# Feed-forward down stage, first layer-norm and u-projection order, and the store of the latent RMS factors

A Trainium2 kernel in Tile, reviewed for correctness before it was run.

## The reference

~~~python
import math
import jax, jax.numpy as jnp
from jax import lax
import numpy as np
D_MODEL = 1024
BATCH = 1
SEQ = 1024
DEPTH = 1
PLE_DIM = 256
MLA_HEADS = 8
QK_NOPE = 64
QK_ROPE = 32
V_HEAD = 64
Q_LORA = 384
KV_LORA = 256
ROPE_THETA = 10000.0
Q_BLOCK = 128
SSM_WIDTH = 512
SSM_GROUP = 16
SSM_GROUPS = SSM_WIDTH // SSM_GROUP
SSM_STATE = 64
DT_MIN = 1e-3
DT_MAX = 1e-1
D_FF = 2816
LN_EPS = 1e-5
RMS_EPS = 1e-6
ALPHA = (2.0 * DEPTH) ** 0.25
BETA = (8.0 * DEPTH) ** -0.25
MLA_WIDTH = MLA_HEADS * V_HEAD
SPLIT_POINTS = (Q_LORA,
                Q_LORA + KV_LORA,
                Q_LORA + KV_LORA + QK_ROPE,
                Q_LORA + KV_LORA + QK_ROPE + SSM_WIDTH,
                Q_LORA + KV_LORA + QK_ROPE + SSM_WIDTH + D_MODEL)
IN_COLS = Q_LORA + KV_LORA + QK_ROPE + SSM_WIDTH + 2 * D_MODEL
kernel_name = "hybrid_mla_s5_macaron_deepnorm_encoder"
def layer_norm(x, g, b):
    xf = x.astype(jnp.float32)
    mu = jnp.mean(xf, axis=-1, keepdims=True)
    var = jnp.mean(jnp.square(xf - mu), axis=-1, keepdims=True)
    y = (xf - mu) * lax.rsqrt(var + LN_EPS)
    return (y * g.astype(jnp.float32) + b.astype(jnp.float32)).astype(x.dtype)
def rms_norm(x, g):
    xf = x.astype(jnp.float32)
    y = xf * lax.rsqrt(jnp.mean(jnp.square(xf), axis=-1, keepdims=True) + RMS_EPS)
    return (y * g.astype(jnp.float32)).astype(x.dtype)
def swiglu(x, w1, w3, w2):
    return (jax.nn.silu(x @ w1) * (x @ w3)) @ w2
def rope_tables(seq_len, dtype):
    pos = jnp.arange(seq_len, dtype=jnp.float32)
    inv_freq = ROPE_THETA ** (-jnp.arange(0, QK_ROPE, 2, dtype=jnp.float32) / QK_ROPE)
    ang = pos[:, None] * inv_freq[None, :]
    return jnp.cos(ang).astype(dtype), jnp.sin(ang).astype(dtype)
def apply_rope(x, cos, sin):
    half = x.shape[-1] // 2
    x1, x2 = x[..., :half], x[..., half:]
    return jnp.concatenate([x1 * cos - x2 * sin, x2 * cos + x1 * sin], axis=-1)
def mla_attention(q_lat, kv_lat, k_rope, q_norm_g, kv_norm_g, w_uq, w_uk, w_uv):
    B, S, _ = q_lat.shape
    cos, sin = rope_tables(S, q_lat.dtype)
    c_q = rms_norm(q_lat, q_norm_g)
    q = jnp.einsum('bsr,rhd->bshd', c_q, w_uq)
    q_nope = q[..., :QK_NOPE]
    q_rope = apply_rope(q[..., QK_NOPE:], cos[:, None, :], sin[:, None, :])
    c_kv = rms_norm(kv_lat, kv_norm_g)
    k_nope = jnp.einsum('bsr,rhd->bshd', c_kv, w_uk)
    v = jnp.einsum('bsr,rhd->bshd', c_kv, w_uv)
    k_rope = apply_rope(k_rope, cos, sin)
    scale = (QK_NOPE + QK_ROPE) ** -0.5
    n_blk = S // Q_BLOCK
    qn_blk = q_nope.reshape(B, n_blk, Q_BLOCK, MLA_HEADS, QK_NOPE).transpose(1, 0, 2, 3, 4)
    qr_blk = q_rope.reshape(B, n_blk, Q_BLOCK, MLA_HEADS, QK_ROPE).transpose(1, 0, 2, 3, 4)
    def attend(blk):
        qn, qr = blk
        s = (jnp.einsum('bqhd,bkhd->bhqk', qn, k_nope)
             + jnp.einsum('bqhd,bkd->bhqk', qr, k_rope))
        pr = jax.nn.softmax(s.astype(jnp.float32) * scale, axis=-1).astype(v.dtype)
        return jnp.einsum('bhqk,bkhd->bqhd', pr, v)
    o = lax.map(attend, (qn_blk, qr_blk))
    return o.transpose(1, 0, 2, 3, 4).reshape(B, S, MLA_WIDTH)
def _ssm_combine(left, right):
    a_l, b_l = left
    a_r, b_r = right
    return a_r * a_l, a_r * b_l + b_r
def s5_direction(u, lam_re, lam_im, log_dt, b_re, b_im, c_re, c_im, reverse):
    S = u.shape[1]
    f32 = jnp.float32
    lam = lax.complex(lam_re.astype(f32), lam_im.astype(f32))
    dt = jnp.exp(log_dt.astype(f32))[:, None]
    lam_bar = jnp.exp(lam * dt)
    b = lax.complex(b_re.astype(f32), b_im.astype(f32))
    b_bar = ((lam_bar - 1.0) / lam)[..., None] * b
    bu = jnp.einsum('bsgc,gpc->sbgp', u.astype(jnp.complex64), b_bar)
    a = jnp.broadcast_to(lam_bar[None, None], (S, 1) + lam_bar.shape)
    _, xs = lax.associative_scan(_ssm_combine, (a, bu), reverse=reverse, axis=0)
    c = lax.complex(c_re.astype(f32), c_im.astype(f32))
    return jnp.einsum('sbgp,gcp->bsgc', xs, c).real
def s5_branch(u, f_params, b_params, d_skip, w_glu):
    B, S, _ = u.shape
    ug = u.astype(jnp.float32).reshape(B, S, SSM_GROUPS, SSM_GROUP)
    y = (s5_direction(ug, *f_params, reverse=False)
         + s5_direction(ug, *b_params, reverse=True)
         + d_skip.astype(jnp.float32) * ug)
    y = y.reshape(B, S, SSM_WIDTH).astype(u.dtype)
    z = jax.nn.gelu(y)
    return z * jax.nn.sigmoid(z @ w_glu)
def setup_inputs(seed: int = 0) -> dict:
    key = jax.random.key(seed)
    ks = iter(jax.random.split(key, 64))
    f32 = jnp.float32
    L, D, G, P, C = DEPTH, D_MODEL, SSM_GROUPS, SSM_STATE, SSM_GROUP
    def nrm(shape, scale):
        return jax.random.normal(next(ks), shape, f32) * scale
    def gain(n):
        return 1.0 + nrm((L, n), 0.02)
    def bias(n):
        return nrm((L, n), 0.02)
    def ssm_dir():
        lam_re = -0.5 + nrm((L, G, P), 0.01)
        lam_im = math.pi * jnp.arange(P, dtype=f32) + nrm((L, G, P), 0.01)
        log_dt = jax.random.uniform(next(ks), (L, G), f32, math.log(DT_MIN), math.log(DT_MAX))
        b_re = nrm((L, G, P, C), (2.0 * C) ** -0.5)
        b_im = nrm((L, G, P, C), (2.0 * C) ** -0.5)
        c_re = nrm((L, G, C, P), (2.0 * P) ** -0.5)
        c_im = nrm((L, G, C, P), (2.0 * P) ** -0.5)
        return lam_re, lam_im, log_dt, b_re, b_im, c_re, c_im
    x = nrm((BATCH, SEQ, D), 1.0)
    p = nrm((DEPTH, BATCH, SEQ, PLE_DIM), 1.0)
    ffn1_w1 = nrm((L, D, D_FF), D ** -0.5)
    ffn1_w3 = nrm((L, D, D_FF), D ** -0.5)
    ffn1_w2 = nrm((L, D_FF, D), BETA * D_FF ** -0.5)
    ln1_g, ln1_b = gain(D), bias(D)
    w_in = nrm((L, D, IN_COLS), D ** -0.5)
    q_norm_g = gain(Q_LORA)
    kv_norm_g = gain(KV_LORA)
    w_uq = nrm((L, Q_LORA, MLA_HEADS, QK_NOPE + QK_ROPE), Q_LORA ** -0.5)
    w_uk = nrm((L, KV_LORA, MLA_HEADS, QK_NOPE), KV_LORA ** -0.5)
    w_uv = nrm((L, KV_LORA, MLA_HEADS, V_HEAD), BETA * KV_LORA ** -0.5)
    w_o_attn = nrm((L, MLA_WIDTH, D), BETA * MLA_WIDTH ** -0.5)
    (ssm_lam_re_f, ssm_lam_im_f, ssm_log_dt_f, ssm_b_re_f, ssm_b_im_f,
     ssm_c_re_f, ssm_c_im_f) = ssm_dir()
    (ssm_lam_re_b, ssm_lam_im_b, ssm_log_dt_b, ssm_b_re_b, ssm_b_im_b,
     ssm_c_re_b, ssm_c_im_b) = ssm_dir()
    ssm_d = nrm((L, G, C), 1.0)
    w_glu = nrm((L, SSM_WIDTH, SSM_WIDTH), SSM_WIDTH ** -0.5)
    w_o_ssm = nrm((L, SSM_WIDTH, D), BETA * SSM_WIDTH ** -0.5)
    w_out = nrm((L, D, D), BETA * D ** -0.5)
    ln2_g, ln2_b = gain(D), bias(D)
    ffn2_w1 = nrm((L, D, D_FF), D ** -0.5)
    ffn2_w3 = nrm((L, D, D_FF), D ** -0.5)
    ffn2_w2 = nrm((L, D_FF, D), BETA * D_FF ** -0.5)
    ln3_g, ln3_b = gain(D), bias(D)
    ple_w_proj = nrm((L, PLE_DIM, D), BETA * PLE_DIM ** -0.5)
    ple_w_gate = nrm((L, D, D), D ** -0.5)
    ln4_g, ln4_b = gain(D), bias(D)
    return {
        "x": x, "p": p,
        "ffn1_w1": ffn1_w1, "ffn1_w3": ffn1_w3, "ffn1_w2": ffn1_w2,
        "ln1_g": ln1_g, "ln1_b": ln1_b,
        "w_in": w_in, "q_norm_g": q_norm_g, "kv_norm_g": kv_norm_g,
        "w_uq": w_uq, "w_uk": w_uk, "w_uv": w_uv, "w_o_attn": w_o_attn,
        "ssm_lam_re_f": ssm_lam_re_f, "ssm_lam_im_f": ssm_lam_im_f, "ssm_log_dt_f": ssm_log_dt_f,
        "ssm_b_re_f": ssm_b_re_f, "ssm_b_im_f": ssm_b_im_f,
        "ssm_c_re_f": ssm_c_re_f, "ssm_c_im_f": ssm_c_im_f,
        "ssm_lam_re_b": ssm_lam_re_b, "ssm_lam_im_b": ssm_lam_im_b, "ssm_log_dt_b": ssm_log_dt_b,
        "ssm_b_re_b": ssm_b_re_b, "ssm_b_im_b": ssm_b_im_b,
        "ssm_c_re_b": ssm_c_re_b, "ssm_c_im_b": ssm_c_im_b,
        "ssm_d": ssm_d, "w_glu": w_glu, "w_o_ssm": w_o_ssm, "w_out": w_out,
        "ln2_g": ln2_g, "ln2_b": ln2_b,
        "ffn2_w1": ffn2_w1, "ffn2_w3": ffn2_w3, "ffn2_w2": ffn2_w2,
        "ln3_g": ln3_g, "ln3_b": ln3_b,
        "ple_w_proj": ple_w_proj, "ple_w_gate": ple_w_gate,
        "ln4_g": ln4_g, "ln4_b": ln4_b,
    }
def reference(x, p, ffn1_w1, ffn1_w3, ffn1_w2, ln1_g, ln1_b,
              w_in, q_norm_g, kv_norm_g, w_uq, w_uk, w_uv, w_o_attn,
              ssm_lam_re_f, ssm_lam_im_f, ssm_log_dt_f, ssm_b_re_f, ssm_b_im_f,
              ssm_c_re_f, ssm_c_im_f,
              ssm_lam_re_b, ssm_lam_im_b, ssm_log_dt_b, ssm_b_re_b, ssm_b_im_b,
              ssm_c_re_b, ssm_c_im_b,
              ssm_d, w_glu, w_o_ssm, w_out, ln2_g, ln2_b,
              ffn2_w1, ffn2_w3, ffn2_w2, ln3_g, ln3_b,
              ple_w_proj, ple_w_gate, ln4_g, ln4_b):
    for i in range(DEPTH):
        x = layer_norm(ALPHA * x + 0.5 * swiglu(x, ffn1_w1[i], ffn1_w3[i], ffn1_w2[i]),
                       ln1_g[i], ln1_b[i])
        proj = x @ w_in[i]
        q_lat, kv_lat, k_rope, u, g_a, g_b = jnp.split(proj, SPLIT_POINTS, axis=-1)
        y_a = mla_attention(q_lat, kv_lat, k_rope, q_norm_g[i], kv_norm_g[i],
                            w_uq[i], w_uk[i], w_uv[i]) @ w_o_attn[i]
        f_params = (ssm_lam_re_f[i], ssm_lam_im_f[i], ssm_log_dt_f[i],
                    ssm_b_re_f[i], ssm_b_im_f[i], ssm_c_re_f[i], ssm_c_im_f[i])
        b_params = (ssm_lam_re_b[i], ssm_lam_im_b[i], ssm_log_dt_b[i],
                    ssm_b_re_b[i], ssm_b_im_b[i], ssm_c_re_b[i], ssm_c_im_b[i])
        y_b = s5_branch(u, f_params, b_params, ssm_d[i].reshape(SSM_GROUPS, SSM_GROUP),
                        w_glu[i]) @ w_o_ssm[i]
        merged = jax.nn.sigmoid(g_a) * y_a + jax.nn.sigmoid(g_b) * y_b
        x = layer_norm(ALPHA * x + merged @ w_out[i], ln2_g[i], ln2_b[i])
        x = layer_norm(ALPHA * x + 0.5 * swiglu(x, ffn2_w1[i], ffn2_w3[i], ffn2_w2[i]),
                       ln3_g[i], ln3_b[i])
        ple = jax.nn.sigmoid(x @ ple_w_gate[i]) * (p[i] @ ple_w_proj[i])
        x = layer_norm(ALPHA * x + ple, ln4_g[i], ln4_b[i])
    return x
_first_inputs = setup_inputs
def setup_inputs(seed=0):
    import zlib
    import numpy as np
    out = dict(_first_inputs(seed))
    spreads = {}
    factors = {'ln1_g': 2.759,
     'ln1_b': 2.773,
     'q_norm_g': 8.0,
     'kv_norm_g': 8.0,
     'w_uq': 8.0,
     'w_uk': 8.0,
     'w_uv': 7.645,
     'w_o_attn': 7.629,
     'ssm_lam_re_f': 64.0,
     'ssm_lam_im_f': 64.0,
     'ssm_log_dt_f': 64.0,
     'ssm_b_re_f': 64.0,
     'ssm_b_im_f': 64.0,
     'ssm_c_re_f': 64.0,
     'ssm_c_im_f': 64.0,
     'ssm_lam_re_b': 64.0,
     'ssm_lam_im_b': 64.0,
     'ssm_log_dt_b': 64.0,
     'ssm_b_re_b': 64.0,
     'ssm_b_im_b': 64.0,
     'ssm_c_re_b': 64.0,
     'ssm_c_im_b': 64.0,
     'w_glu': 26.456,
     'ln2_g': 2.806,
     'ln2_b': 2.899,
     'ln3_g': 7.703,
     'ln3_b': 8.108,
     'ln4_g': 8.413,
     'ln4_b': 8.019,
     'ssm_d': 8.0,
     'w_o_ssm': 8.0}
    for name, (base, spread) in spreads.items():
        noise = np.random.default_rng([zlib.crc32(name.encode()), seed]).standard_normal(out[name].shape)
        drawn = base * np.exp(spread * noise) if base else spread * noise
        out[name] = __import__('jax').numpy.asarray(drawn.astype(out[name].dtype))
    for name, factor in factors.items():
        out[name] = (out[name] * factor).astype(out[name].dtype)
    return out
_narrow_inputs = setup_inputs
def setup_inputs(seed=0):
    out = dict(_narrow_inputs(seed))
    wider = {'ln3_g': 3.07, 'ln3_b': 3.07, 'ln4_g': 3.26, 'ln4_b': 3.26}
    for name, times in wider.items():
        mean = out[name].mean()
        out[name] = (mean + times * (out[name] - mean)).astype(out[name].dtype)
    return out
_drawn_inputs = setup_inputs
def setup_inputs(seed=0):
    import zlib
    import numpy as np
    out = dict(_drawn_inputs(seed))
    spreads = {}
    factors = {}
    for name, (base, spread) in spreads.items():
        noise = np.random.default_rng([zlib.crc32(name.encode()), seed]).standard_normal(out[name].shape)
        drawn = base * np.exp(spread * noise) if base else spread * noise
        out[name] = __import__('jax').numpy.asarray(drawn.astype(out[name].dtype))
    for name, factor in factors.items():
        out[name] = (out[name] * factor).astype(out[name].dtype)
    return out
~~~

## The kernel before

This version passed the check below.

Parts that the change does not touch are left out, as marked.

~~~python
from contextlib import ExitStack
from itertools import chain
import concourse.bass as bass
from concourse import mybir
from concourse.masks import make_identity
from concourse._compat import with_exitstack
F32 = mybir.dt.float32
F32R = mybir.dt.float32r
BF16 = mybir.dt.bfloat16
I32 = mybir.dt.int32
AF = mybir.ActivationFunctionType
ALU = mybir.AluOpType
AX = mybir.AxisListType
PSUM = bass.MemoryType.PSUM
DRAM = bass.MemoryType.DRAM
ALPHA = 2.0 ** 0.25
LN_EPS = 1e-5
RMS_EPS = 1e-6
D = 1024
NF = 22
HEADS = 8
SCALE = 96.0 ** -0.5
CH = 3
HB = 3
RAW = 4
NP = NF // 2
DUOS = [(p, min(2, NP - p)) for p in range(0, NP, 2)]
@with_exitstack
def layer_kernel(ctx, tc, A):
    nc = tc.nc
    enter = ctx.enter_context
    V, S, G, PE = nc.vector, nc.scalar, nc.gpsimd, nc.tensor
    cst = enter(tc.tile_pool(name="cst", bufs=1))
    wts = enter(tc.tile_pool(name="wts", bufs=3))
    xts = enter(tc.tile_pool(name="xts", bufs=4))
    sml = enter(tc.tile_pool(name="sml", bufs=4))
    dram = enter(tc.tile_pool(name="dram", bufs=1, space=DRAM))
    pup = enter(tc.tile_pool(name="pup", bufs=2, space=PSUM))
    pdn = enter(tc.tile_pool(name="pdn", bufs=4, space=PSUM))
    idt = cst.tile([128, 128], F32, name="idt")
# ... lines 41 to 44 left out
    def load_raw(src, n=1024, note=None):
        raw = wts.tile([128, n], F32, tag="raw", bufs=RAW, name="raw")
# ... lines 47 to 50 left out
    def wload(src, tag="u", pool=None, bufs=None, n=1024):
        pool = pool or wts
        raw = load_raw(src, n)
        hi = pool.tile([128, n], F32R, tag=tag if tag == "v" else tag + "h", bufs=bufs, name="whi")
        lo = pool.tile([128, n], F32R, tag=tag if tag == "v" else tag + "l", bufs=bufs, name="wlo")
# ... lines 56 to 63 left out
    def xtiles():
        hi = [xts.tile([128, 8, 512], F32R, tag="x", name="xhi") for _ in range(2)]
        lo = [xts.tile([128, 8, 512], F32R, tag="x", name="xlo") for _ in range(2)]
        return hi, lo
    def up(ps, w, xT, h):
        wh, wl = w
        mm3(ps, [((wh[:, k * 128:k * 128 + 128], wl[:, k * 128:k * 128 + 128]),
                  (xT[0][h][:, k, :], xT[1][h][:, k, :])) for k in range(8)])
    def up_pair(ps, ws, xT, h):
        for k in range(8):
            ks = slice(k * 128, k * 128 + 128)
            for p, (wh, wl) in zip(ps, ws):
                for i, (a, b) in enumerate(((wh, xT[0]), (wh, xT[1]), (wl, xT[0]))):
                    PE.matmul(p, lhsT=a[:, ks], rhs=b[h][:, k, :],
                              start=(k == 0 and i == 0), stop=(k == 7 and i == 2))
    def ln_params(t, g, b):
        for i, src in enumerate((g, b)):
            nc.sync.dma_start(t[:, i, :], src.to_broadcast([128, D]))
        return t[:, 0, :], t[:, 1, :]
    def layer_norm(a, sums, gt, bt, pool, out=None):
        nm, sq, v, y, rs = [sml.tile([128, 1], F32, tag=f"ln{i}", name=f"ln{i}") for i in range(5)]
        V.tensor_scalar(out=nm, in0=sums[:, 0:1], scalar1=sums[:, 1:2], scalar2=-1.0 / D,
                        op0=ALU.add, op1=ALU.mult)
        scratch = pool.tile([128, 1024], BF16, tag="s", bufs=2, name="scr")
# ... lines 88 to 96 left out
        for c in cs:
            V.scalar_tensor_tensor(out=a[:, c], in0=a[:, c], scalar=nm, in1=gt[:, c], op0=ALU.add, op1=ALU.mult)
        for c in cs:
            V.scalar_tensor_tensor(out=a[:, c], in0=a[:, c], scalar=rs, in1=bt[:, c], op0=ALU.mult, op1=ALU.add)
            if out is not None:
                nc.sync.dma_start(out[:, c], a[:, c])
    def transpose_in(a, j, xT, late):
        hi, lo = xT
        h, c = divmod(j, 4)
        cs = slice(c * 128, c * 128 + 128)
        n = 4 if late else 8
        for k0 in range(0, 8, n):
            t = (pdn if late else pup).tile([128, n * 128], F32, tag="dn" if late else "up", name="tln")
            for k in range(n):
                PE.transpose(t[:, k * 128:k * 128 + 128], a[:, (k0 + k) * 128:(k0 + k) * 128 + 128], idt)
            split(t.rearrange("p (k n) -> p k n", k=n), hi[h][:, k0:k0 + n, cs], lo[h][:, k0:k0 + n, cs])
    def blocks_of(xa, tb, tc_, td):
# ... lines 114 to 118 left out
    def turned(srcs):
        t = pup.tile([128, 512 * len(srcs)], F32, tag="up", name="tln")
        for i, src in enumerate(srcs):
            for k in range(4):
                PE.transpose(t[:, i * 512 + k * 128:i * 512 + k * 128 + 128], src[:, k * 128:k * 128 + 128], idt)
        return t.rearrange("p (k n) -> p k n", n=128)
    def transpose_blocks(a, j, X):
# ... lines 126 to 132 left out
        split(t[:, 4:8, :], tc_[0][:, 4:8, cs], tc_[1][:, 4:8, cs])
    def differences(b11, b21, b12, b22):
        V.tensor_tensor(out=b22, in0=b22, in1=b12, op=ALU.subtract)
        V.tensor_tensor(out=b12, in0=b12, in1=b11, op=ALU.subtract)
        V.tensor_tensor(out=b11, in0=b22, in1=b11, op=ALU.add)
        V.tensor_tensor(out=b21, in0=b21, in1=b11, op=ALU.subtract)
    behind_splits = []
    def norm_in(steps, acc, gt, bt, xT, pool, done=None, lag=3, blocks=False):
        ready = []
        def bring(late):
            j = ready.pop(0)
            if blocks:
                transpose_blocks(acc, j, xT)
            else:
                transpose_in(acc[j], j, xT, late)
            if done:
                done(j)
        def finish(n=8):
            while ready and n:
                bring(True)
                n -= 1
        for j, sums in steps:
            with ExitStack() as after:
                for i in behind_splits:
                    after.enter_context(tc.issue_after(i.ins))
                layer_norm(acc[j], sums, gt, bt, pool)
            ready.append(j)
            if len(ready) > lag and ready[0] < 4:
                bring(False)
        return finish
    def down(acc, hs, ws, first, last):
        for j in range(8):
            sums = sml.tile([128, 2], F32, tag="sums", bufs=8, name="sums")
            for n in range(2):
                js, ns = slice(j * 128, j * 128 + 128), slice(n * 512, n * 512 + 512)
                p = pdn.tile([128, 512], F32, tag="dn", name="pd")
                mm3(p, [((h[0][:, js], h[1][:, js]), (w[0][:, ns], w[1][:, ns]))
                        for h, w in zip(hs, ws)])
                a = acc[j][:, ns]
                if first or last:
                    V.scalar_tensor_tensor(out=a, in0=a, scalar=ALPHA if first else 1.0, in1=p,
                                           op0=ALU.mult, op1=ALU.add,
                                           accum_out=sums[:, n:n + 1] if last else None)
                else:
                    V.tensor_tensor(out=a, in0=a, in1=p, op=ALU.add)
            yield j, sums
    def prod(out, a, b, first):
        n = 0
        for k in range(4):
            ks = slice(k * 128, k * 128 + 128)
            for x, y in ((a[0], b[0]), (a[0], b[1]), (a[1], b[0])):
                PE.matmul(out, lhsT=x[:, ks], rhs=y[:, k, :], start=(first and n == 0), stop=(n == 11),
                          skip_group_check=True)
                n += 1
    def slabs_in(src, p):
        return load_raw(src[p]), load_raw(src[p + NP])
    def sums_of(fp, r1, r2, hl=None):
        l, r = slice(0, 512), slice(512, 1024)
        if hl is None:
            hl = [wts.tile([128, 1024], F32R, tag=t, name=n) for t, n in (("uh", "whi"), ("ul", "wlo"))]
            split(r1, *hl)
        c = fp.tile([128, 1024], F32, tag="v", bufs=4, name="c")
        V.tensor_tensor(out=c[:, r], in0=r2[:, l], in1=r2[:, r], op=ALU.add)
        V.tensor_tensor(out=c[:, l], in0=c[:, r], in1=r1[:, l], op=ALU.subtract)
        sh, sl = [wts.tile([128, 1024], F32R, tag=t, name=n) for t, n in (("uh", "shi"), ("ul", "slo"))]
        split(c, sh, sl)
        V.tensor_tensor(out=r2[:, l], in0=r1[:, l], in1=r2[:, l], op=ALU.subtract)
        th, tl = [fp.tile([128, 1024], F32R, tag="v", bufs=4, name=n) for n in ("thi", "tlo")]
        split(r2, th, tl)
        V.tensor_tensor(out=r1[:, l], in0=r1[:, r], in1=c[:, l], op=ALU.subtract)
        f = fp.tile([128, 1024], F32R, tag="v", bufs=4, name="fhl")
        split(r1[:, l], f[:, l], f[:, r])
# ... lines 205 to 207 left out
    def plain(B, ws, half, row, s):
        u, g = [pdn.tile([128, 512], F32, tag="dn", name=n) for n in ("pu", "pg")]
        for i, b in enumerate(((B[1], B[2]), (B[4], B[3]))[half]):
            for k in range(4):
                ks = slice(i * 512 + k * 128, i * 512 + k * 128 + 128)
                for o, w in zip((u, g), ws):
                    wh, wl = w[row]
                    for m, (x, y) in enumerate(((wh, 0), (wh, 1), (wl, 0))):
                        PE.matmul(o, lhsT=x[:, ks], rhs=b[y][:, k, :], start=(i == 0 and k == 0 and m == 0),
                                  stop=(i == 1 and k == 3 and m == 2), skip_group_check=True)
            yield
        S.activation(s, u, AF.Silu)
        V.scalar_tensor_tensor(out=s, in0=s, scalar=0.5, in1=g, op0=ALU.mult, op1=ALU.mult)
    def ffn_up(fp, X, w1, w3, hd, first):
        l, r = slice(0, 512), slice(512, 1024)
        def big(name):
            return fp.tile([128, 1024], F32, tag="a", bufs=8, name=name)
        def product(A, B, left, right, d21, begun):
            x, z = begun
            y = pup.tile([128, 512], F32, tag="up", name="py")
# ... lines 228 to 239 left out
        def banks():
            return [pdn.tile([128, 512], F32, tag="dn", name=n) for n in ("px", "pz")]
        def start(A, B):
# ... lines 243 to 245 left out
            return x, z
        def finish(p, s1, s2):
            c1, c2 = big("c1"), big("c2")
            V.tensor_tensor(out=c1[:, l], in0=s1[:, r], in1=s2[:, r], op=ALU.add)
            V.tensor_tensor(out=c1[:, r], in0=c1[:, l], in1=s1[:, l], op=ALU.subtract)
            V.tensor_tensor(out=c2[:, l], in0=s1[:, l], in1=s1[:, r], op=ALU.subtract)
            V.tensor_tensor(out=c2[:, r], in0=s2[:, l], in1=c1[:, r], op=ALU.subtract)
            for i, t in ((1, s1[:, l]), (2, s2[:, l]), (4, s2[:, r]), (5, c1[:, l]), (6, c1[:, r]),
                         (7, c2[:, l]), (3, c2[:, r])):
                nc.sync.dma_start(hd[i - 1][p // 2][:, p % 2, :], t)
        s0, ends = first()
        for p in range(1, NP):
            A1 = sums_of(fp, *slabs_in(w1, p))
            begun = start(A1, X)
            if p == 1:
                ends()
                finish(0, *s0)
            s1, s2 = big("s1"), big("s2")
            product(A1, X, s1, s2, lambda x: S.activation(s2[:, l], x, AF.Silu), begun)
# ... lines 265 to 272 left out
            V.scalar_tensor_tensor(out=s2[:, r], in0=s2[:, r], scalar=0.5, in1=e2[:, r],
                                   op0=ALU.mult, op1=ALU.mult)
            finish(p, s1, s2)
    def ffn_down(fp, acc, x0, hd, w2, homes, hs):
        W, ends = {}, {}
        sums = [sml.tile([128, 2], F32, tag="sums", bufs=8, name="sums") for _ in range(8)]
        def block(i, q):
            p, n = DUOS[q]
            t, o = (W[i], p) if p < 8 else (ends[i[0]], 3 * i[1] + p - 8)
            return t[:, o:o + n, :]
        def fetch(i):
# ... lines 284 to 286 left out
            for q in range(len(DUOS)):
                p, n = DUOS[q]
                behind(lambda: nc.sync.dma_start(block(i, q), w2[i[0], i[1]][:, p:p + n, :]))
        def behind(load):
            if hs:
# ... lines 292 to 295 left out
        X = [pdn.tile([128, 512], F32, tag="dn", name="pd") for _ in range(4)]
        follows = {1: 5, 5: 6, 6: 3, 3: 7, 7: 2, 2: 4}
        ahead = None
        def hload(i, q):
            n = DUOS[q][1] * 512
            return load_raw(hd[i - 1][q].rearrange("p a b -> p (a b)")[:, 0:n], n, hs)
        def add(out, j, n, ps, first, last):
            a = acc[j][:, n * 512:n * 512 + 512]
            if first or last:
                V.scalar_tensor_tensor(out=a, in0=a, scalar=ALPHA if first else 1.0, in1=ps, op0=ALU.mult, op1=ALU.add,
                                       accum_out=sums[j][:, n:n + 1] if last else None)
            else:
                V.tensor_tensor(out=a, in0=a, in1=ps, op=ALU.add)
        b11, b12, b21, b22 = (0, 0), (0, 1), (1, 0), (1, 1)
        stages = ((1, 0, True, [(0, 0, True, False)]), (5, 1, True, [(4, 1, True, False)]),
                  (6, 0, False, [(0, 1, True, False)]), (3, 1, False, [(0, 1, False, True)]),
                  (7, 0, False, [(4, 1, False, True)]), (2, 1, True, [(0, 0, False, True)]),
                  (4, 0, False, [(4, 0, True, True)]))
        want = {1: b11, 5: b12, 6: b22, 2: b21}
        right = {1: b11, 5: b11, 6: b11, 3: b22, 7: b12, 2: b21, 4: b11}
        less = {5: (b12, b11), 6: (b22, b11), 7: (b22, b12), 4: (b21, b11)}
        for i, bank, fresh, reads in stages:
            if i == 1:
                fetch(want[i])
            if bank == 1 and fresh:
                yy = [pup.tile([128, 1024], F32, tag="up", name="pdy") for _ in range(2)]
                Y = [t[:, c:c + 512] for t in yy for c in (0, 512)]
            P = Y if bank else X
            held = []
            for q, (p, n) in enumerate(DUOS):
                if q == 0:
                    h = ahead or hload(i, 0)
                else:
                    h = hload(i, q)
                if q == len(DUOS) - 1 and i != 4:
                    ahead = hload(follows[i], 0)
                if q == 2 and i != 4 and follows[i] in want:
                    fetch(want[follows[i]])
                if q == 4 and i in (1, 5):
                    for j in range(4):
                        behind(lambda: nc.sync.dma_start(acc[j + (i == 5) * 4], x0[j + (i == 5) * 4]))
                w = block(right[i], q)
                if i in less:
                    x, y = (block(b, q) for b in less[i])
                    V.tensor_tensor(out=w, in0=x, in1=y, op=ALU.subtract)
                hh, hl = [wts.tile([128, 1024], F32R, tag=t, name=o) for t, o in (("uh", "hh"), ("ul", "hl"))]
                wh, wl = [fp.tile([128, 1024], F32R, tag="v", bufs=4, name=o) for o in ("wh", "wl")]
                split(h[:, 0:n * 512], hh[:, 0:n * 512], hl[:, 0:n * 512])
                last = split(w, *[t[:, 0:n * 512].rearrange("p (a b) -> p a b", a=n) for t in (wh, wl)])
                held.append((p, n, hh, hl, wh, wl))
                if i == 4 and 0 < q < 5:
                    behind_splits[:] = last
                    yield q - 1, sums[q - 1]
                    behind_splits.clear()
                if i == 4 and q == 4:
                    continue
                def part(t, first_p=held[0][0]):
                    for p, n, hh, hl, wh, wl in held:
                        for a in range(n):
                            ts = slice(a * 512 + t * 128, a * 512 + t * 128 + 128)
                            ws = slice(a * 512, a * 512 + 512)
                            for m, (x, y) in enumerate(((hh, wh), (hh, wl), (hl, wh))):
                                PE.matmul(P[t], lhsT=x[:, ts], rhs=y[:, ws], start=(fresh and p + a == 0 and m == 0),
                                          stop=(p + a == NP - 1 and m == 2), skip_group_check=True)
                for t in range(4):
                    part(t)
                    if q == len(DUOS) - 1:
                        for j, nn, first, last in reads:
                            add(None, j + t, nn, P[t], first, last)
                        if i == 4:
                            yield 4 + t, sums[4 + t]
                held = []
    def tok(t):
        return t.rearrange("(p j) d -> j p d", j=8)
    gad = dram.tile([8, 128, 1024], F32, name="gad")
    gbd = dram.tile([8, 128, 1024], F32, name="gbd")
    mbd = dram.tile([8, 128, 1024], F32, name="mbd")
    latd = dram.tile([6, 128, 1024], F32, name="latd")
    rmsd = dram.tile([2, 1, 1024], F32, name="rmsd")
    ud = dram.tile([4, 128, 1024], F32, name="ud")
    zd = dram.tile([4, 128, 1024], F32, name="zd")
    def half(state, h):
        for w, p in zip(*state):
            up(p[:, h * 512:h * 512 + 512], w, x1T, h)
    def begin(jobs):
        state = ([wload(A[src][m]) for src, m, _, _ in jobs],
                 [pup.tile([128, 1024], F32, tag="up", name="pg") for _ in jobs])
        half(state, 0)
        return state
    def project(ev, jobs, state=None):
        state = state or begin(jobs)
        half(state, 1)
        for (_, m, func, dst), p in zip(jobs, state[1]):
            o = ev.tile([128, 1024], F32, tag="ev", bufs=2, name="og")
# ... lines 390 to 394 left out
    x1d = dram.tile([8, 128, 1024], F32, name="x1d")
    def xx(name, dt=F32R, shape=(128, 8, 512)):
        return xts.tile(list(shape), dt, tag="x", name=name)
    hd = dram.tile([7, 6, 128, 2, 512], F32, name="hd")
    with tc.tile_pool(name="f1", bufs=1, reuse_waits="tile") as fp:
        def fx(name, dt=F32R, shape=(128, 8, 512)):
            return fp.tile(list(shape), dt, tag="x", bufs=3, name=name)
# ... lines 402 to 404 left out
        def first1():
            ws = []
            for name in ("ffn1_w1", "ffn1_w3"):
                raw = load_raw_tile()
                hl = [wts.tile([128, 1024], F32R, tag=t, name=n) for t, n in (("uh", "whi"), ("ul", "wlo"))]
# ... lines 410 to 415 left out
            def bring(h, kp):
                raw = raws[h][kp] = fp.tile([128, 2, 512], F32, tag="a", bufs=8, name="rawx")
                for i in range(2):
                    nc.sync.dma_start(raw[:, i], A["xT"][h, :, 2 * kp + i, :])
                return raw
            part(slice(0, 256))
# ... lines 422 to 432 left out
            more.append([fp.tile([128, 1024], F32R, tag="v", bufs=4, name=n) for n in ("whi", "wlo")])
# ... lines 434 to 450 left out
            for row, s in ((1, s2), (0, s1)):
                last.append(plain(X1, w, 1, row, s[:, r]))
                next(last[-1]), next(last[-1])
            for _ in last[0]:
# ... lines 455 to 463 left out
        def load_raw_tile():
            return wts.tile([128, 1024], F32, tag="raw", bufs=RAW, name="raw")
        ffn_up(fp, X1, A["ffn1_w1"], A["ffn1_w3"], hd, first1)
        acc = [fp.tile([128, 1024], F32, tag="a", bufs=8, name="acc") for _ in range(8)]
        homes = {(0, 0): fx, ("end", 0): fx, (0, 1): xx, (1, 1): xx, ("end", 1): xx, (1, 0): xx}
        hs = []
        dn = ffn_down(fp, acc, tok(A["x"]), hd, A["ffn1_w2"], homes, hs)
        def spill(j):
            nc.sync.dma_start(x1d[j], acc[j])
        first = next(dn)
        with tc.issue_after(hs[-8].ins):
            ln = ln_params(fx("ln", F32, (128, 2, 1024)), A["ln1_g"], A["ln1_b"])
        x1T = xtiles()
        finish = norm_in(chain([first], dn), acc, *ln, x1T, fp, spill, 2)
        us = [wload(A["w_u"][m]) if m < 3 else wload(A["w_u"][m], "v", fp, 4) for m in range(4)]
        for h in range(2):
            if h == 0:
                ps = [t[:, c:c + 512] for t in [pup.tile([128, 1024], F32, tag="up", name="pu") for _ in range(2)]
                      for c in (0, 512)]
            else:
                ps = [pdn.tile([128, 512], F32, tag="dn", name="pu") for _ in range(4)]
            for c in (0, 256) if h == 0 else (None,):
                for w, p in zip(us, ps):
                    if c is None:
                        up(p, w, x1T, h)
                    else:
                        mm3(p[:, c:c + 256], [(tuple(t[:, k * 128:k * 128 + 128] for t in w),
                                               tuple(t[0][:, k, c:c + 256] for t in x1T)) for k in range(8)])
            if h == 0:
                finish()
            for m, p in enumerate(ps):
                o = fp.tile([128, 512], F32, tag="s", bufs=2, name="ou")
                S.activation(o, p, AF.Copy)
                nc.sync.dma_start(ud[m][:, h * 512:h * 512 + 512], o)
    def latents(ev, tp):
        ones = tp.tile([128, 1], F32, name="ones")
        V.memset(ones, 1.0)
        def t(i, shape=(128, 512)):
            return tp.tile(list(shape), F32, tag=("WTr", "WTi", "M")[i], bufs=2, name="r")
        def squares(i, m0, n):
            tot = [t(0), t(0)]
            for m in range(m0, m0 + n):
                o = project(ev, [("w_lat", m, AF.Copy, latd)])
                for h in range(2):
                    sq = tot[h] if m == m0 else t(1)
# ... lines 509 to 512 left out
        def roots(i, n, tot):
            p = pdn.tile([128, 512], F32, tag="dn", name="pms")
            for j in range(8):
                PE.matmul(p[:, j:j + 1], lhsT=tot[j // 4][:, j % 4 * 128:j % 4 * 128 + 128], rhs=ones,
                          start=True, stop=True)
            v, s, y = [sml.tile([128, 8], F32, tag=f"rms{k}", bufs=2, name="rms") for k in range(3)]
            V.tensor_scalar(out=v, in0=p[:, 0:8], scalar1=1.0 / (128 * n), scalar2=RMS_EPS,
# ... lines 520 to 523 left out
            V.tensor_tensor(out=s, in0=s, in1=v, op=ALU.mult)
            V.tensor_scalar(out=s, in0=s, scalar1=-0.5, scalar2=1.5, op0=ALU.mult, op1=ALU.add)
            V.tensor_tensor(out=y, in0=y, in1=s, op=ALU.mult)
            nc.sync.dma_start(rmsd[i].rearrange("a (j p) -> p (a j)", j=8), y)
        q, _ = squares(0, 0, 3)
        kv, last = squares(1, 3, 2)
        roots(0, 3, q)
        project(ev, [("w_lat", 5, AF.Copy, latd)])
        roots(1, 2, kv)
        return last
    def attention(ap, ssm_out, second):
        Ps, qs, vts, pts, wq = {}, {}, {}, {}, []
        ap.tile([128, 1024], F32, tag="P", bufs=3, name="P0")
        tab = ap.tile([128, 1024], F32, name="tab")
        kt = [[ap.tile([128, 1024], F32R, name=f"k{e}{i}") for i in range(2)] for e in range(2)]
# ... lines 539 to 549 left out
        def values(hd):
            w = wload(A["w_uv"][hd // 4], n=512)
            vt = bp.tile([128, 8, 512], F32R, tag="vt", bufs=1, name="vt")
            for j in range(8):
                p = pdn.tile([128, 512], F32, tag="dn", name="pv")
# ... lines 555 to 561 left out
        def keys(pr):
            w = wload(A["w_uk"][pr], n=256)
            for h in range(2):
                sl = slice(h * 512, h * 512 + 512)
                p = pdn.tile([128, 512], F32, tag="dn", name="pk")
# ... lines 567 to 571 left out
        def queries(hd, h):
            e = hd % 2
            R = (even, odd)[e]
            if h == 0:
                wq[:] = wload(A["w_uq"][hd], n=384)
                qs[hd] = [ap.tile([128, 1024], F32R, tag=t, bufs=2, name=t) for t in ("qh", "ql")]
# ... lines 578 to 582 left out
            p = pdn.tile([128, 512], F32, tag="dn", name="pq")
            mm3(p, [(tuple(t[:, k * 128:k * 128 + 128] for t in wq),
                     (cq[k][0][:, sl], cq[k][1][:, sl])) for k in range(3)])
            t = ap.tile([128, 512], F32, tag="qt", bufs=2, name="qt")
            n, b, r = R["nope"], R["both"], R["plain"]
            S.activation(t[b], p[b], AF.Copy)
            split(p[n], qh[n], ql[n])
            G.tensor_tensor(out=t[b], in0=t[b], in1=tab[b, sl], op=ALU.mult)
            V.tensor_tensor(out=t[r], in0=t[r], in1=t[R["swap"]], op=ALU.add)
            S.activation(qh[r], t[r], AF.Copy)
            G.tensor_tensor(out=ql[r], in0=t[r], in1=qh[r].bitcast(F32), op=ALU.subtract)
        def weights(i):
            hd, n = divmod(i, 8)
# ... lines 596 to 599 left out
            p = pup.tile([128, 1024], F32, tag="up", name="ps")
# ... lines 601 to 603 left out
            mx = sml.tile([128, 1], F32, tag="mx", name="mx")
            sm = sml.tile([128, 1], F32, tag="sm", name="sm")
            V.reduce_max(mx, p, axis=AX.X)
            V.tensor_scalar(out=mx, in0=mx, scalar1=-SCALE, scalar2=None, op0=ALU.mult)
            P = ap.tile([128, 1024], F32, tag="P", bufs=3, name="P")
# ... lines 609 to 612 left out
        def turn(i):
            P = Ps.pop(i)
            if i % 2 == 0:
                where = [("pt0", "pt1"), ("ps0", "ps1")][i % 4 // 2], ("pt0", "pt1")
                pts[i // 2] = [[bp.tile([128, 4, 256], F32R, tag=tag, name="pt", bufs=2 if tag[1] == "t" else 1)
                                for tag in tags] for tags in where]
            cs = slice((i % 2) * 128, (i % 2) * 128 + 128)
            for q in range(2):
                tp = pdn.tile([128, 512], F32, tag="dn", name="tpp")
                for k in range(4):
                    PE.transpose(tp[:, k * 128:k * 128 + 128],
                                 P[:, (q * 4 + k) * 128:(q * 4 + k) * 128 + 128], idt)
                h, l = pts[i // 2][q]
                split(tp.rearrange("p (k n) -> p k n", k=4), h[:, :, cs], l[:, :, cs])
        def mix(i):
            hd, n = divmod(i, 4)
            pr, e = divmod(hd, 2)
            vt, pt = vts[hd // 4], pts.pop(i)
            p = pdn.tile([128, 512], F32, tag="dn", name="pov")
            c0 = (pr % 2) * 256 + e * 128
            for k in range(8):
                for b in range(2):
                    PE.matmul(p[:, 0:256], lhsT=vt[:, k, c0:c0 + 128], rhs=pt[k // 4][b][:, k % 4, :],
                              start=(k == 0 and b == 0), stop=(k == 7 and b == 1))
            o = ap.tile([128, 256], F32, tag="o", bufs=2, name="o")
            r, x = (slice(0, 64), slice(64, 128)) if e == 0 else (slice(64, 128), slice(0, 64))
            S.activation(o[r], p[x, 0:256], AF.Copy)
            V.tensor_tensor(out=o[r], in0=o[r], in1=p[r, 0:256], op=ALU.add)
            cs = slice(n * 256, n * 256 + 256)
            S.activation(Oh[r, pr, cs], o[r], AF.Copy)
            G.tensor_tensor(out=Ol[r, pr, cs], in0=o[r], in1=Oh[r, pr, cs].bitcast(F32), op=ALU.subtract)
        def ahead(i):
            hd, n = divmod(i, 8)
            if i < 64:
                if i and i % 16 == 0:
                    keys(hd // 2)
                weights(i)
                for h in range(2):
                    b = i + 7 - 3 * h
                    if b % 8 == 0 and 0 < b < 64:
                        queries(b // 8, h)
        keys(0)
# ... lines 655 to 664 left out
        Oh, Ol = [xts.tile([128, 4, 1024], F32R, tag="x", name="mx") for _ in range(2)]
# ... lines 666 to 677 left out
    def slab4(w, i):
        return [tuple(t[:, (i * 4 + k) * 128:(i * 4 + k) * 128 + 128] for t in w) for k in range(4)]
    aside, left = ExitStack(), ExitStack()
    pool = lambda stack, name, **kw: stack.enter_context(
        tc.tile_pool(name=name, bufs=1, reuse_waits="tile", **kw))
    sp = pool(left, "s5")
    s5p = pool(left, "s5p")
    step = s5_branch(tc, A, ud, zd, sp, s5p, dram, pdn, idt)
    next(step)
    step.send(latents(sp, s5p))
    for t in range(8):
        if t:
            next(step)
        for _ in range(1 if t in (0, 7) else 2):
            project(sp, [gates.pop(0)])
    job = [gates.pop(0)]
    begun = begin(job)
    last = next(step)
    with tc.issue_after(last.ins):
        project(sp, job, begun)
        project(sp, gates)
    zh, zl = [xts.tile([128, 4, 1024], F32R, tag="x", name="zs") for _ in range(2)]
    for m in range(4):
        for h in range(2):
            cs = slice(h * 512, h * 512 + 512)
            t = s5p.tile([128, 512], F32, tag=("c_re", "c_im", "bb_re", "bb_im", "T1r", "T1i", "Wr", "Wi")[2 * m + h],
                         name="zi")
            nc.sync.dma_start(t, zd[m][:, cs])
            split(t, zh[:, m, cs], zl[:, m, cs])
    left.close()
    ckp, shs = pool(aside, "ckp", side="right"), ExitStack()
    shp = pool(shs, "shp", side="right")
    sh, sl_ = [shp.tile([128, 4, 1024], F32R, name=n) for n in ("sh", "sl")]
    with tc.tile_pool(name="s5z", bufs=1, reuse_waits="tile") as zp:
        gq = zp.tile([128, 5], F32, name="gq")
# ... lines 713 to 715 left out
        for m in range(4):
            z = zp.tile([128, 1024], F32, tag="zT", bufs=4, name="zT")
            nc.sync.dma_start(z, zd[m])
            zT.append(z)
        lat, rstd = {}, {}
        for i, ms in ((1, (3, 4)), (0, (0, 1, 2))):
            r = zp.tile([128, 1024], F32, tag="rms", bufs=2, name="rms")
            nc.sync.dma_start(r, rmsd[i].to_broadcast([128, 1024]))
            for m in ms:
                lat[m] = zp.tile([128, 1024], F32, tag="lat", bufs=5, name="lat")
                nc.sync.dma_start(lat[m], latd[m])
                rstd[m] = r
        for m in range(4):
            w = wg[m // 2]
            p = pup.tile([128, 1024], F32, tag="up", name="pglu")
            for h in range(2):
                cs = slice(h * 512, h * 512 + 512)
                mm3(p[:, cs], [(wk, (zh[:, k, cs], zl[:, k, cs])) for k, wk in enumerate(slab4(w, m % 2))])
                s = zp.tile([128, 512], F32, tag="sg", bufs=2, name="sg")
# ... lines 735 to 737 left out
        ca, cb = [xts.tile([128, 4, 1024], F32R, tag="x", name="mx") for _ in range(2)]
        ckl = ckp.tile([128, 2, 1024], F32R, name="ckl")
        cq = [(ca[:, k, :], cb[:, k, :]) for k in range(3)]
        ckv = [(ca[:, 3, :], ckl[:, 0, :]), (cb[:, 3, :], ckl[:, 1, :])]
        for i in (3, 4, 0, 1, 2):
# ... lines 743 to 745 left out
            split(lat[i], hi, lo)
    gt = []
    def ssm_out(ms):
        for mm in ms:
            w = wload(A["w_o_ssm"][mm])
            for m in (2 * mm, 2 * mm + 1):
                if m % 4 == 0:
                    gt[:] = [xts.tile([128, 4, 1024], F32, tag="x", name="gb")]
                    for i in range(4):
                        nc.sync.dma_start(gt[0][:, i, :], gbd[m + i])
                o = gt[0][:, m % 4, :]
                p = pup.tile([128, 1024], F32, tag="up", name="pyb")
                for h in range(2):
# ... lines 759 to 769 left out
    x2d = dram.tile([8, 128, 1024], F32, name="x2d")
    fa = enter(tc.tile_pool(name="fa", bufs=1, reuse_waits="tile"))
    with tc.tile_pool(name="f2", bufs=1, reuse_waits="tile") as fp:
        acc = [fa.tile([128, 1024], F32, tag="a", bufs=8, name="acc") for _ in range(8)]
        for j in range(8):
            nc.sync.dma_start(acc[j], x1d[j])
        gt, bt = ln_params(fp.tile([128, 2, 1024], F32, name="ln"), A["ln2_g"], A["ln2_b"])
        mg = []
        def merge(m, w, hs, ws):
            ws.append(wload(A["w_out"][m], "d", fp, CH))
            if m % 4 == 0:
                mg[:] = [xts.tile([128, 4, 1024], F32, tag="x", name="mg") for _ in range(2)]
# ... lines 782 to 785 left out
            hh = fp.tile([128, 1024], F32R, tag="hh", bufs=HB, name="mh")
            hl = fp.tile([128, 1024], F32R, tag="hl", bufs=HB, name="ml")
            hs.append((hh, hl))
            p = pup.tile([128, 1024], F32, tag="up", name="pya")
            for h in range(2):
                sl = slice(h * 512, h * 512 + 512)
                mm3(p[:, sl], [(wk, (Oh[:, k, sl], Ol[:, k, sl])) for k, wk in enumerate(slab4(w, m % 2))])
                t = fp.tile([128, 512], F32, tag="s", bufs=2, name="mt")
# ... lines 794 to 812 left out
        X2 = [xa, tb, None, None]
        def store(j):
            nc.sync.dma_start(x2d[j], acc[j])
        finish = norm_in(chain([first], steps), acc, gt, bt, X2, fp, store, 3, True)
    fb = enter(tc.tile_pool(name="fb", bufs=1, reuse_waits="tile"))
    class Both:
        def tile(self, *args, **kw):
            return (fa if kw.get("tag") == "a" else fb).tile(*args, **kw)
    def x16(name, dt=F32R, shape=(128, 8, 512)):
        return fb.tile(list(shape), dt, tag="x", bufs=3, name=name)
# ... lines 823 to 825 left out
    def first2():
        l, r = slice(0, 512), slice(512, 1024)
        w = [[None, None], [None, None]]
        for row, i, name in ((0, 0, "ffn2_w1"), (0, 1, "ffn2_w3"), (1, 0, "ffn2_w1"), (1, 1, "ffn2_w3")):
            if row and i:
                hl = [fp.tile([128, 1024], F32R, tag="v", bufs=4, name=n) for n in ("whi", "wlo")]
# ... lines 832 to 835 left out
        s1, s2 = [wts.tile([128, 1024], F32, tag="raw", bufs=RAW, name="raw") for _ in range(2)]
# ... lines 837 to 869 left out
    acc = [fa.tile([128, 1024], F32, tag="a", bufs=8, name="acc") for _ in range(8)]
# ... lines 871 to 886 left out
    for n in range(2):
        ns = slice(n * 512, n * 512 + 512)
        def extra(i, src):
            if n == 0:
                hl = [fp.tile([128, 1024], F32R, tag="v", bufs=4, name=m) for m in ("whi", "wlo")]
# ... lines 892 to 897 left out
        for j in range(8):
# ... lines 899 to 902 left out
            p = pdn.tile([128, 512], F32, tag="dn", name="pgate")
# ... lines 904 to 906 left out
            q = pdn.tile([128, 512], F32, tag="dn", name="pproj")
            mm3(q, [((pT[k][0][:, js], pT[k][1][:, js]),
                     tuple(w[:, k * 512:k * 512 + 512] for w in wp)) for k in range(2)])
            s = fp.tile([128, 512], F32, tag="s", bufs=2, name="gs")
            S.activation(s, p, AF.Sigmoid)
            V.tensor_tensor(out=s, in0=s, in1=q, op=ALU.mult)
            if n == 0:
                sums4.append(sml.tile([128, 2], F32, tag="sums", bufs=8, name="sums4"))
# ... lines 915 to 923 left out
MAGIC = 12582912.0
def s5_branch(tc, A, ud, zd, keep, pool, dram, pdn, idt):
    nc = tc.nc
    V, S, G, PE = nc.vector, nc.scalar, nc.gpsimd, nc.tensor
    MUL, ADD, SUB = ALU.mult, ALU.add, ALU.subtract
    def tile(shape, tag, bufs=1, dt=F32):
        return pool.tile([128] + shape, dt, tag=tag, bufs=bufs, name=tag)
# ... lines 931 to 949 left out
    def stt(out, a, s, b, op0, op1, eng=G):
# ... lines 951 to 953 left out
        w = pool.tile([128, 32], F32, tag="w", bufs=2, name="w")
# ... lines 955 to 960 left out
    def exp(out, x):
        q, r, p, z = t32("eq"), t32("er"), t32("ep"), t32("ez")
        ei = pool.tile([128, 32], I32, tag="ei", bufs=1, name="ei")
# ... lines 964 to 1015 left out
    PV = [tile([32, 8], f"PV{i}") for i in range(2)]
    PW = [tile([32, 8], f"PW{i}") for i in range(2)]
# ... lines 1018 to 1101 left out
    kd = dram.tile([8, 64, 240], F32, name="kd")
    def gen(t):
# ... lines 1104 to 1119 left out
        WT = []
        for w, tag in ((Wr, "WTr"), (Wi, "WTi")):
            ps = pdn.tile([128, 512], F32, tag="dn", name="pw")
# ... lines 1123 to 1132 left out
        pk = pdn.tile([128, 512], F32, tag="dn", name="pkx")
# ... lines 1134 to 1137 left out
        K = tile([240], "K")
# ... lines 1139 to 1145 left out
        M = tile([4, 128], "M", 2)
# ... lines 1147 to 1149 left out
        C_, S_ = tile([4, 8, 16], "Cw"), tile([4, 8, 16], "Sw")
        with tc.issue_after(tie.ins) if t == 0 else ExitStack():
            cmul(C_, S_, (x(T2[0]), x(T2[1])), (y(T1[0]), y(T1[1])), g2, V)
        CS = [o.rearrange("p s a b -> p s (a b)") for o in (C_, S_)]
        return Vf, WT, M, CS
    def scan(t, ops):
        Vf, WT, M, (C_, S_) = ops
        E = []
        for i in range(2):
            e = pdn.tile([128, 512], F32, tag="dn", name="pe")
# ... lines 1160 to 1176 left out
        X = x1, x3 = tile([4, 128], "Xr"), tile([4, 128], "Xi")
# ... lines 1178 to 1190 left out
    def read_out(t, ops, X):
        Vf, _, M, _ = ops
        yp = pdn.tile([128, 512], F32, tag="dn", name="py")
# ... lines 1194 to 1204 left out
    U = keep.tile([128, 32, 128], F32, name="U")
# ... lines 1206 to 1212 left out
    for t in range(8):
        X = scan(t, ops)
# ... lines 1215 to 1219 left out
def pack(inputs):
# ... lines 1221 to 1278 left out
    out["eye16"] = np.tile(np.eye(16, dtype=np.float32), (8, 1))
# ... lines 1280 to 1287 left out
def kernel(**inputs):
# ... lines 1289 to 1293 left out
    for name, a in pack(inputs).items():
        arrays[f"in_{name}_dram"] = a
        aps[name] = nc.dram_tensor(f"in_{name}_dram", a.shape, mybir.dt.from_np(a.dtype),
                                   kind="ExternalInput").ap()
    aps["out"] = nc.dram_tensor("out_0_dram", (1024, 1024), F32, kind="ExternalOutput").ap()
# ... lines 1299 to 1303 left out
~~~

## The change

The edit shortens three serial stretches. In `ffn_down` the last weight difference is formed one stage earlier, in place, so that stage 4 can split its weights at once. In the first feed-forward block, layer norms of token blocks 4 to 7 are held until the first half of the u projection is issued, and blocks 2 and 3 are transposed between the two column passes. The RMS factors are turned on TensorE into eight contiguous rows before they go to DRAM, and that store is issued after the first gate projection.

~~~diff
--- before.py
+++ after.py
@@ -136,23 +136,30 @@
         V.tensor_tensor(out=b12, in0=b12, in1=b11, op=ALU.subtract)
         V.tensor_tensor(out=b11, in0=b22, in1=b11, op=ALU.add)
         V.tensor_tensor(out=b21, in0=b21, in1=b11, op=ALU.subtract)
     behind_splits = []
-    def norm_in(steps, acc, gt, bt, xT, pool, done=None, lag=3, blocks=False):
-        ready = []
+    def norm_in(steps, acc, gt, bt, xT, pool, done=None, lag=3, blocks=False, hold=False):
+        ready, left = [], []
         def bring(late):
             j = ready.pop(0)
             if blocks:
                 transpose_blocks(acc, j, xT)
             else:
                 transpose_in(acc[j], j, xT, late)
             if done:
                 done(j)
-        def finish(n=8):
+        def finish(n=8, late=True):
+            while left and late:
+                j, sums = left.pop(0)
+                layer_norm(acc[j], sums, gt, bt, pool)
+                ready.append(j)
             while ready and n:
                 bring(True)
                 n -= 1
         for j, sums in steps:
+            if hold and j > 3:
+                left.append((j, sums))
+                continue
             with ExitStack() as after:
                 for i in behind_splits:
                     after.enter_context(tc.issue_after(i.ins))
                 layer_norm(acc[j], sums, gt, bt, pool)
@@ -312,9 +319,9 @@
                   (7, 0, False, [(4, 1, False, True)]), (2, 1, True, [(0, 0, False, True)]),
                   (4, 0, False, [(4, 0, True, True)]))
         want = {1: b11, 5: b12, 6: b22, 2: b21}
         right = {1: b11, 5: b11, 6: b11, 3: b22, 7: b12, 2: b21, 4: b11}
-        less = {5: (b12, b11), 6: (b22, b11), 7: (b22, b12), 4: (b21, b11)}
+        less = {5: (b12, b11), 6: (b22, b11), 7: (b22, b12)}
         for i, bank, fresh, reads in stages:
             if i == 1:
                 fetch(want[i])
             if bank == 1 and fresh:
@@ -342,8 +349,10 @@
                 wh, wl = [fp.tile([128, 1024], F32R, tag="v", bufs=4, name=o) for o in ("wh", "wl")]
                 split(h[:, 0:n * 512], hh[:, 0:n * 512], hl[:, 0:n * 512])
                 last = split(w, *[t[:, 0:n * 512].rearrange("p (a b) -> p a b", a=n) for t in (wh, wl)])
                 held.append((p, n, hh, hl, wh, wl))
+                if i == 2:
+                    V.tensor_tensor(out=block(b11, q), in0=w, in1=block(b11, q), op=ALU.subtract)
                 if i == 4 and 0 < q < 5:
                     behind_splits[:] = last
                     yield q - 1, sums[q - 1]
                     behind_splits.clear()
@@ -473,17 +482,19 @@
         first = next(dn)
         with tc.issue_after(hs[-8].ins):
             ln = ln_params(fx("ln", F32, (128, 2, 1024)), A["ln1_g"], A["ln1_b"])
         x1T = xtiles()
-        finish = norm_in(chain([first], dn), acc, *ln, x1T, fp, spill, 2)
+        finish = norm_in(chain([first], dn), acc, *ln, x1T, fp, spill, 2, hold=True)
         us = [wload(A["w_u"][m]) if m < 3 else wload(A["w_u"][m], "v", fp, 4) for m in range(4)]
         for h in range(2):
             if h == 0:
                 ps = [t[:, c:c + 512] for t in [pup.tile([128, 1024], F32, tag="up", name="pu") for _ in range(2)]
                       for c in (0, 512)]
             else:
                 ps = [pdn.tile([128, 512], F32, tag="dn", name="pu") for _ in range(4)]
             for c in (0, 256) if h == 0 else (None,):
+                if c == 256:
+                    finish(late=False)
                 for w, p in zip(us, ps):
                     if c is None:
                         up(p, w, x1T, h)
                     else:
@@ -523,15 +534,21 @@
             V.tensor_tensor(out=s, in0=y, in1=y, op=ALU.mult)
             V.tensor_tensor(out=s, in0=s, in1=v, op=ALU.mult)
             V.tensor_scalar(out=s, in0=s, scalar1=-0.5, scalar2=1.5, op0=ALU.mult, op1=ALU.add)
             V.tensor_tensor(out=y, in0=y, in1=s, op=ALU.mult)
-            nc.sync.dma_start(rmsd[i].rearrange("a (j p) -> p (a j)", j=8), y)
+            def store():
+                q = pdn.tile([128, 512], F32, tag="dn", name="prs")
+                PE.transpose(q[0:8, 0:128], y, idt)
+                o = sp.tile([8, 128], F32, tag="ev", bufs=2, name="or")
+                S.activation(o, q[0:8, 0:128], AF.Copy)
+                nc.sync.dma_start(rmsd[i].rearrange("a (j p) -> (a j) p", j=8), o)
+            return store
         q, _ = squares(0, 0, 3)
         kv, last = squares(1, 3, 2)
-        roots(0, 3, q)
+        stores = [roots(0, 3, q)]
         project(ev, [("w_lat", 5, AF.Copy, latd)])
-        roots(1, 2, kv)
-        return last
+        stores.append(roots(1, 2, kv))
+        return last, stores
     def attention(ap, ssm_out, second):
         Ps, qs, vts, pts, wq = {}, {}, {}, {}, []
         ap.tile([128, 1024], F32, tag="P", bufs=3, name="P0")
         tab = ap.tile([128, 1024], F32, name="tab")
@@ -683,14 +700,17 @@
     sp = pool(left, "s5")
     s5p = pool(left, "s5p")
     step = s5_branch(tc, A, ud, zd, sp, s5p, dram, pdn, idt)
     next(step)
-    step.send(latents(sp, s5p))
+    last, stores = latents(sp, s5p)
+    step.send(last)
     for t in range(8):
         if t:
             next(step)
         for _ in range(1 if t in (0, 7) else 2):
             project(sp, [gates.pop(0)])
+        while stores:
+            stores.pop(0)()
     job = [gates.pop(0)]
     begun = begin(job)
     last = next(step)
     with tc.issue_after(last.ins):
~~~

## The check

The check is the build for the chip, then a run in the instruction-level simulator with its race detector on. The run must end, and the outputs must be finite and agree with the reference within bounds. The ways it can end:

A. it passes
B. a data race: two accesses to the same memory (SBUF, PSUM or DRAM) that nothing orders, a PSUM bank conflict among them
C. a semaphore race: a wait that different increments can meet, or an increment or clear that is not ordered with a wait and can change what the wait sees
D. deadlock or hang: instructions wait on each other for ever, whether the build finds the cycle, the simulator stops, or the run times out
E. NaN or inf turns up in an output or on the way
F. wrong values: finite, but they differ from the reference by more than the check allows
G. a read of memory that was never written or still holds another tile's data, or an access out of bounds
H. the build refuses the kernel: no space, an operand or instruction that the hardware rules do not allow, or a check of the builder such as low-precision accumulation
I. the chip stops the program with an error

## The review, before the run

**Weight difference moved to stage 2 (most numerically exposed).**
- The old stage 4 had `less[4] = (b21, b11)` and `right[4] = b11`, so it wrote b11 = b21 - b11.
- Stage 2 has `right[2] = b21`, so `w` is b21. The new line writes `block(b11, q) = w - block(b11, q)`, which has the same operands, sign and in-place form.
- Between stages 6 and 4, stage 3 reads b22, stage 7 writes b12 from b22 and b12, and stage 2 reads b21. None needs the old b11.
- `q` covers all six DUOS in both stages. For p = 8 and p = 10, `block` selects `ends[0]` offsets 0:2 and 2:3 for b11, and the same offsets of `ends[1]` for b21. Shapes match.
- Tile sees the stage 6 split reads, this write and the stage 4 split read as accesses to one tile. b21 is now released earlier, which only frees a slot sooner.

**Held layer norms.**
- `dn` yields j = 0..3 at q = 1..4 of stage 4, then 4..7.
- With lag 2, j = 2 brings block 0 and j = 3 brings block 1. The loop ends with ready = [2, 3] and left = [4, 5, 6, 7].
- The pass with c = 0 reads x1T columns 0:256 of half 0, which are exactly blocks 0 and 1.
- Before c = 256, `finish(late=False)` skips `left` and brings 2 and 3, which fill columns 256:512.
- The later `finish()` normalises 4..7 and brings them before h = 1 reads half 1. Every block is spilled to `x1d` once.
- The other visible `norm_in` call leaves `hold` False, so its `left` stays empty. `n` keeps its position in `finish`.

**Slots and banks around the hold.**
- `sums` has eight buffers for eight tiles, and nothing else uses that tag before the held norms.
- The `"s"` scratches of 4..7 are still written before the `"ou"` tiles that share the tag.
- The `ps` tiles occupy both `pup` buffers, but the late transposes use `pdn`. Its four X tiles are finished once `dn` is exhausted.
- Held norms need no `uh`, `ul` or `v` slot, so the live `us` weights cannot block them.
- x1T needs two `xts` slots for half 0 and two more at `finish()`. The four `xx` weight tiles are dead after stage 2 at the latest.
- In each u bank the c = 0 group is stopped before c = 256 starts. The second start clears written-bits but not data, as the Trainium skill's PSUM page states, so the first columns survive.

**RMS store (least trusted place).**
- `y` is [128, 8]. The transpose gives `q[0:8, 0:128]`, so o[j, p] = y[p, j].
- The destination `"a (j p) -> (a j) p"` puts it at j*128 + p, as the old `"p (a j)"` form did.
- Only the eight written PSUM partitions are copied.
- `y` and `i` are locals of each `roots` call, so the two closures do not mix. Tag `rms2` has two buffers and two live tiles.
- `sp` is bound before `latents` runs and stays open until `left.close()`. The `"ev"` slot is sized by the [128, 1024] tile, with the same `bufs=2`.
- The new `pdn` tile is allocated between s5 steps. `gen`, `scan` and `read_out` show only short-lived `dn` tiles, at most the pair in `scan`. Even if that pair crossed a yield, two of four slots would remain.
- Both stores run at t = 0, ahead in code of the broadcast read of `rmsd`. The DRAM tile's tracking orders that read.
- `last` still reaches `step.send` unchanged.

**Space and numerics.** No new tag or pool appears. The fp32 transpose with `idt` is the form used elsewhere; only its 8-column input is not seen in other shown code. The documented out = in.T @ identity allows it.

The residual doubt is the hidden s5 yields and a builder rule on the narrow transpose.

A 0.91, B 0.01, C 0.005, D 0.03, E 0.005, F 0.015, G 0.01, H 0.01, I 0.005.

Forecast: A.

## The result

The version passed the check. It also gave the right result on a Trainium2 chip.

## An earlier try

An earlier version of this change deadlocked:

~~~text
DeadlockException: Deadlock detected!
Tile raw_5596 (needed by I-5597, InstDMACopy from kernel.py::47) is waiting for a slot of tag 'raw' (without tag= or offset=, a tile's tag is its name) of pool 'wts' (bufs=4); all of that tag's slots are held by raw_5346, raw_5406, raw_5470, raw_5536.
Tile whi_5348 (needed by I-5350, InstActivation from kernel.py::43) is waiting for a slot of tag 'uh' of pool 'wts' (bufs=3); all of that tag's slots are held by whi_4553, whi_4559, whi_4565.
Tile tln_4673 (needed by I-4674, InstMatmult from kernel.py::111) is waiting for a slot of tag 'up' of pool 'pup' (bufs=2); all of that tag's slots are held by pu_4575, pu_4576.
If the tiles on a line above must be live at the same time, raise bufs= for their tag or give some of them another tag.
  line 1319, in kernel: with _tile.TileContext(nc, schedule_with_timeline_sim=True) as tc:
~~~

From that version to this one:

~~~diff
--- before.py
+++ after.py
@@ -147,19 +147,19 @@
                 transpose_in(acc[j], j, xT, late)
             if done:
                 done(j)
         def finish(n=8, late=True):
             while left and late:
                 j, sums = left.pop(0)
                 layer_norm(acc[j], sums, gt, bt, pool)
                 ready.append(j)
             while ready and n:
-                bring(late)
+                bring(True)
                 n -= 1
         for j, sums in steps:
             if hold and j > 3:
                 left.append((j, sums))
                 continue
             with ExitStack() as after:
                 for i in behind_splits:
                     after.enter_context(tc.issue_after(i.ins))
                 layer_norm(acc[j], sums, gt, bt, pool)
~~~

## Why

**Transposes between the two column passes.** This place decided the outcome, because the earlier try failed exactly here. In code order:

- `ps` is made of two tiles of tag `up` of `pup` (`bufs=2`) in the `if h == 0` branch, and the pass with c = 0 writes them, which takes both slots.
- `finish(late=False)` then transposes blocks 2 and 3.
- The pass with c = 256 and `S.activation(o, p, AF.Copy)` come after that, and only then are the `ps` tiles released.

In the earlier try, `bring(late)` passed False on to `transpose_in`, which then took its tile from `pup`. The tool reports `tln_4673` waiting for tag `up`, held by `pu_4575` and `pu_4576`.

The numbers place it. Between 4576 and 4673 lie 96 numbers: four outputs times 24 matmuls, if `mm3` issues three per k as `up_pair` does. So `tln_4673` comes directly after the c = 0 pass and belongs to block 2, the first in `ready`.

The holders were written before the waiter. Their later matmuls and evacuation follow the waiter in code, and those matmuls read the x1T columns that the waiter's result fills. The transposes therefore waited for the `ps` tiles, and the `ps` tiles for the transposes.

The other two lines of the message fit as consequences. The `uh` slots are held by three lower-numbered `whi` tiles, which fit the three `us` weights needed again at h = 1. The `raw` tiles have higher numbers.

The repair is one word, `bring(True)`. The transposes now use `pdn`, four tiles of tag `dn`. The four X tiles held those slots, but the last `add` on each precedes the end of `dn`, and `norm_in` runs `dn` to its end before it returns. In `finish` the flag `late` now only decides whether `left` is drained.

**Which columns each pass reads.** Blocks 0 and 1 are brought inside the loop and fill columns 0:256. Blocks 2 and 3 fill 256:512 before c = 256. Blocks 4 to 7 are normalised and brought by `finish()` before h = 1. Leaving out the call at `if c == 256` would have made that pass read x1T columns that are not yet filled (not run). `sums` has eight buffers for eight tiles, so the held ones keep their slots.

**Weight difference.** The stages run 1, 5, 6, 3, 7, 2, 4. After stage 6 nothing but the old `less[4]` read the value that stage 6 left in b11. In stage 2 `w` is b21, so `V.tensor_tensor(out=block(b11, q), in0=w, in1=block(b11, q), op=ALU.subtract)` forms the same b21 - b11. `split` leaves its source intact: b11 is split in stage 1 and read again through `less[5]`. Keeping entry 4 in `less` as well would give b21 - (b21 - b11), which is the old b11 and wrong values (not run).

**RMS store.** The transpose writes `q[0:8, 0:128]` and the copy reads exactly that, so no unwritten PSUM partition is touched. Element o[j, p] goes to j*128 + p, as before. Both `y` tiles live until `stores.pop(0)()`, and tag `rms2` has two buffers. Reading all 128 partitions of `q` would have met bytes that this tile never wrote (not run).

**Not settled.** The runs judge the whole version, not each of the three edits alone. The yields inside `s5_branch`, the bodies of `mm3` and `split`, and any second use of `ffn_down` lie in lines left out. No timing is shown, so any gain in speed is open.

## On a chip

On the bank of the new transpose TensorE writes and ScalarE reads. The check counts a PSUM bank conflict as a data race, and this version passed it. The Trainium skill's PSUM page says the chip does not arbitrate such accesses: it raises an error, and colliding reads mostly return wrong data. A right result on a Trainium2 chip is reported here, which agrees with the check; how many runs or inputs stand behind that is not shown.

## The review in hindsight

The forecast was right. The step that decided it was: "The `ps` tiles occupy both `pup` buffers, but the late transposes use `pdn`. Its four X tiles are finished once `dn` is exhausted." That names the full pool, the pool actually used, and why the latter is free. The earlier try failed on the first half of that sentence, with the transposes sent to `pup`.

One real flaw is the ranking. The review called the RMS store the "least trusted place" and tied its remaining doubt to "the hidden s5 yields and a builder rule on the narrow transpose". Whether the hold deadlocks turned on one argument: `finish(late=False)` calls `bring(True)`, although the two flags look as if they should agree. Following `bring(late)` as a supposed variant would have shown a tile wanted from a pool whose two holders cannot be released until later code runs. That made it the place to name first. The checks on the stage order, the column ranges and the eight `sums` buffers stand.

## What to carry to other kernels

When work is moved between the first and the last use of tiles that hold all slots of a tag, list which pool and tag each moved instruction's tile comes from. If it is the full tag, and the holders' remaining instructions need the moved work's result, the build deadlocks. When one flag picks the pool and also gates other work, trace each call with its actual value. Read a deadlock message for the line whose holders depend on its waiter; its other lines can be consequences.
